# A change to a kernel

A Trainium2 kernel in Tile. Each change is traced through the code before it is run; then its result is given, and at the end why.

## The inputs

From the reference program:

~~~python
D_MODEL = 1024
BATCH = 1
SEQ = 256
DEPTH = 2
GRID_W = 64
CTX_LEN = 256
H_A = 4
DK_A = 128
DV_A = 128
CONV_K = 5
GDN_CHUNK = 64
HQ_B = 8
HKV_B = 2
GROUP_B = HQ_B // HKV_B
DH_B = 64
WINDOW = 128
WIN_BLOCK = 128
ROPE_BASE = 10000.0
H_C = 4
DK_C = 128
DV_C = 128
HGRN_CHUNK = 64
N_GROUPS = 4
EXPERTS_PER_GROUP = 8
N_EXPERTS = N_GROUPS * EXPERTS_PER_GROUP
TOP_K_IN_GROUP = 2
D_EXPERT = 512
MOE_BLOCK = 128
N_BRANCH = 3
DEEPNORM_ALPHA = (2 * DEPTH) ** 0.25
DEEPNORM_BETA = (8 * DEPTH) ** -0.25
LN_EPS = 1e-5
RMS_EPS = 1e-6
L2_EPS = 1e-6
MASK_VALUE = -1e30
F_FLOOR = 1e-30
A_QKV = 2 * H_A * DK_A + H_A * DV_A
IN_SIZES = (A_QKV, 2 * H_A, 2 * H_A, H_A * DV_A,
            HQ_B * DH_B, HKV_B * DH_B, HKV_B * DH_B,
            H_C * DK_C, 2 * H_C * DK_C, H_C * DV_C, H_C * DV_C,
            N_BRANCH * D_MODEL)
D_IN = sum(IN_SIZES)
IN_SPLIT_POINTS = tuple(int(v) for v in np.cumsum(IN_SIZES)[:-1])
F32 = jnp.float32
~~~

The reference program's inputs, by name, type and shape:

~~~text
x: float32 [1, 256, 1024]
c: float32 [1, 1024]
ctx: float32 [1, 256, 1024]
c_ctx: float32 [1024]
w_mod: float32 [2, 1024, 6144]
b_mod: float32 [2, 6144]
w_in: float32 [2, 1024, 8464]
conv_a: float32 [2, 5, 1536]
gdn_a_log: float32 [2, 2, 4]
gdn_dt_bias: float32 [2, 2, 4]
gdn_norm_w: float32 [2, 128]
attn_sink: float32 [2, 8]
hgrn_lb_logits: float32 [2, 2, 512]
hgrn_norm_w: float32 [2, 128]
w_branch_a: float32 [2, 512, 1024]
w_branch_b: float32 [2, 512, 1024]
w_branch_c: float32 [2, 512, 1024]
w_out: float32 [2, 1024, 1024]
ln1_g: float32 [2, 1024]
ln1_b: float32 [2, 1024]
ln2_g: float32 [2, 1024]
ln2_b: float32 [2, 1024]
w_group: float32 [2, 1024, 4]
b_group: float32 [2, 4]
w_router: float32 [2, 1024, 32]
b_router: float32 [2, 32]
w1: float32 [2, 32, 1024, 512]
w3: float32 [2, 32, 1024, 512]
w2: float32 [2, 32, 512, 1024]
~~~

## The kernel

This version passes the check below. Parts that the changes do not touch are left out, as marked.

~~~python
import math
from contextlib import ExitStack
import numpy as np
import concourse.bass as bass
import concourse.tile as tile
from concourse import mybir
from concourse.bass import ds
from concourse._compat import with_exitstack
F32 = mybir.dt.float32
F32R = mybir.dt.float32r
BF16 = mybir.dt.bfloat16
I32 = mybir.dt.int32
AF = mybir.ActivationFunctionType
OP = mybir.AluOpType
AX = mybir.AxisListType
PSUM = bass.MemoryType.PSUM
DRAM = bass.MemoryType.DRAM
P = 128
D = 1024
KD = D // P
T = 512
NB = T // P
CTX = 256
NLAYER = 2
NH = 4
HID = 512
NE = 32
NG = 4
EPG = 8
QKV = 1536
DIN = 8464
C_BETA = 1536
C_GA = 1552
C_BQ, C_BK, C_BV = 2064, 2576, 2704
C_CQ, C_CF, C_CI, C_CG = 2832, 3344, 4368, 4880
C_MG = 5392
ALPHA = (2 * NLAYER) ** 0.25
LN_EPS, RMS_EPS, L2_EPS = 1e-5, 1e-6, 1e-6
ORDER = ((0, 1, 2, 3), (1, 0, 3, 2))
LEVELS = (64, 32, 16, 8, 4, 2, 1)
RB = 64
N_CST = 5
CST_NAMES = ("ident", "ui", "li", "us", "ls")
# ... lines 44 to 48 left out
    lv = [(p // (2 * hb) == f // (2 * hb)) & (p // hb != f // hb) for hb in LEVELS[3:]] + [p == f]
# ... lines 50 to 63 left out
def backbone(ctx: ExitStack, tc: tile.TileContext, a, out, dbg=None, upto=None):
    nc = tc.nc
    dbg = dbg or {}
    def dump(name, src):
        if name in dbg:
            nc.sync.dma_start(dbg[name], src)
    const = ctx.enter_context(tc.tile_pool(name="const", bufs=1))
    wpool = ctx.enter_context(tc.tile_pool(name="wpool", bufs=4))
    dram = ctx.enter_context(tc.tile_pool(name="dscr", bufs=1, space=DRAM))
    psum = ctx.enter_context(tc.tile_pool(name="psum", bufs=1, space=PSUM))
    def ps_tile(shape, tag="mx", name="ps"):
        return psum.tile(shape, F32, tag=tag, name=name, bufs={"pj": 3, "mx": 4, "md": 1}[tag])
    mm = nc.tensor.matmul
    Q = [slice(32 * q, 32 * q + 32) for q in range(4)]
    cst = const.tile([P, N_CST, P], F32, name="cst")
    nc.sync.dma_start(cst, a["cst"])
    ident, ui, li, us, ls = [cst[:, i] for i in range(N_CST)]
    ones = const.tile([P, P], F32, name="ones")
    nc.vector.memset(ones, 1.0)
    X = const.tile([P, NB, D], F32, name="X")
    def transpose(o, i):
        nc.tensor.transpose(o, i, ident[:i.shape[0], :i.shape[0]])
    def rsqrt(pool, y, x, n, tag):
        t = pool.tile([P, n], F32, name="rq_t", tag="sm", bufs=6)
        h = pool.tile([P, n], F32, name="rq_h", tag="sm", bufs=6)
        nc.vector.tensor_scalar(y.bitcast(I32), x.bitcast(I32), 1, None, op0=OP.arith_shift_right)
        nc.vector.tensor_scalar(y.bitcast(I32), y.bitcast(I32), -1.0, float(0x5f3759df), op0=OP.mult, op1=OP.add)
        nc.vector.tensor_scalar(h, x, -0.5, None, op0=OP.mult)
        for _ in range(3):
            nc.vector.tensor_mul(t, y, y)
            nc.vector.tensor_mul(t, t, h)
            nc.vector.scalar_tensor_tensor(y, t, 1.5, y, op0=OP.add, op1=OP.mult)
    def bcast_rows(dst, src_row):
        nc.sync.dma_start(dst, src_row.partition_broadcast(P))
    def load_row(pool, name, src):
        t = pool.tile([P, D], F32, name=name)
        bcast_rows(t, src)
        return t
    def wtile(name="w"):
        return wpool.tile([P, 2048], F32, tag="hl", name=name)
    def rtile(name="raw"):
        return wpool.tile([P, 1024], F32, tag="raw", name=name)
    BOTH = (nc.gpsimd, nc.vector)
# ... lines 107 to 122 left out
    def col_load(src, c0, cn):
        return (lambda dst: nc.sync.dma_start(dst, src[:, c0:c0 + cn].rearrange("(k p) c -> p k c", p=P))), cn
    def cols_unit(src, c0, n, kt=KD, engines=(nc.gpsimd,)):
        w = 128
        return split_unit(kt, [[col_load(src, c, min(w, c0 + n - c))] for c in range(c0, c0 + n, w)], engines)
    work = []
    state = {"unit": None}
    def enqueue(name, prepare, computes):
        u = {"name": name, "prepare": prepare, "w": None}
        for i, f in enumerate(computes):
            work.append((u, i == 0, f))
    def prepared(u):
        if u["w"] is None:
            u["w"] = u["prepare"]()
        return u["w"]
    def fill(n=1):
        for _ in range(min(n, len(work))):
            u, first, f = work.pop(0)
            w = prepared(u)
            if first:
                nxt = next((x for x, _, _ in work if x is not u), None)
                if nxt is not None:
                    prepared(nxt)
            f(w)
            bg(2)
    def need(*names):
        while any(u["name"] in names for u, _, _ in work):
            fill()
    def mm3(ps, st, mv, kt):
        for k in range(kt):
            mm(ps, st[0](k), mv[0](k), start=(k == 0), stop=False)
            mm(ps, st[0](k), mv[1](k), start=False, stop=False)
            mm(ps, st[1](k), mv[0](k), start=False, stop=(k == kt - 1))
    modT = [const.tile([P, 6, 2, KD], F32, name=f"modT{i}") for i in range(NLAYER)]
    bmT = [const.tile([P, 6, KD], F32, name=f"bmT{i}") for i in range(NLAYER)]
    mod_d = [{v: dram.tile([2, D], F32, name=f"mod_d{i}_{v}") for v in (2, 5)} for i in range(NLAYER)]
    sT = const.tile([P, KD, 32], F32, name="sT")
    lnT = const.tile([P, 4, NLAYER, KD], F32, name="lnT")
    def mod_prepare():
        with tc.tile_pool(name="modp", bufs=1) as pool:
            r = pool.tile([4 * NLAYER * KD, P], F32, name="lnr")
# ... lines 164 to 168 left out
            r = pool.tile([16, P], F32, name="cr")
            nc.sync.dma_start(r[0:8], a["c_ctx"].rearrange("(k p) -> k p", p=P))
            nc.sync.dma_start(r[8:16], a["c"].rearrange("b (k p) -> (b k) p", p=P))
            th = pool.tile([16, P], F32, name="cth")
# ... lines 173 to 179 left out
            for i in range(NLAYER):
                b = pool.tile([6 * KD, P], F32, name="bm", tag="bm")
# ... lines 182 to 187 left out
    def mod_steps(l, v, ahead=0):
        hold = {}
        def load(k):
            if k < KD and k not in hold:
                hold[k] = rtile("wmod")
                nc.sync.dma_start(hold[k], a["w_mod"][l, k * P:(k + 1) * P, v * D:(v + 1) * D])
# ... lines 194 to 210 left out
        def finish():
            row = modp.tile([P, 256], F32, name="row", tag="row")
# ... lines 213 to 225 left out
    modp = ctx.enter_context(tc.tile_pool(name="modrow", bufs=1))
    background = []
    def bg(n):
        for _ in range(min(n, len(background))):
            background.pop(0)()
    def mod_rows(pool, l, v, streams):
        t = {s: pool.tile([P, D], F32, name=f"mrow{v}_{s}") for s in streams}
        for s in streams:
            bcast_rows(t[s], mod_d[l][v][s])
        return t
    lbD = dram.tile([2, 2, HID], F32, name="lbD")
    def lower_bounds(pool):
        lg = pool.tile([2, 3, HID], F32, name="lg")
        nc.sync.dma_start(lg[:, 0:2], a["hgrn_lb_logits"])
        nc.vector.tensor_max(lg[:, 2], lg[:, 0], lg[:, 1])
        for i in range(2):
            nc.vector.tensor_sub(lg[:, i], lg[:, i], lg[:, 2])
            nc.scalar.activation(lg[:, i], lg[:, i], AF.Exp)
        nc.vector.tensor_add(lg[:, 2], lg[:, 0], lg[:, 1])
        nc.vector.reciprocal(lg[:, 2], lg[:, 2])
        nc.vector.tensor_mul(lg[:, 0], lg[:, 1], lg[:, 2])
        nc.vector.tensor_scalar(lg[:, 1], lg[:, 0], -1.0, 1.0, op0=OP.mult, op1=OP.add)
        nc.scalar.dma_start(lbD.rearrange("x d h -> d x h"), lg[:, 0:2])
    def scale_shift(l, vsh, norm=None):
        sc, sh = modT[l][:, vsh + 1], modT[l][:, vsh]
        if norm is None:
            return sc, sh
        nl, i = norm
        t = const.tile([P, 2, 2, KD], F32, name=f"ss{l}_{vsh}")
        full = [P, 2, KD]
        nc.gpsimd.tensor_mul(t[:, 0], sc, lnT[:, i, nl][:, None, :].to_broadcast(full))
        nc.gpsimd.tensor_mul(t[:, 1], sc, lnT[:, i + 1, nl][:, None, :].to_broadcast(full))
        nc.gpsimd.tensor_add(t[:, 1], t[:, 1], sh)
        return t[:, 0], t[:, 1]
    def x_T(b0, nb, k):
        ps = ps_tile([P, 512])
        for b in range(nb):
            transpose(ps[:, b * P:(b + 1) * P], X[:, b0 + b, k * P:(k + 1) * P])
        return ps[:, :nb * P]
    def normalise(bs):
        n = len(bs)
        mv = const.tile([P, n, 2], F32, name="bmv", tag="bmv", bufs=2)
        ve, r = [const.tile([P, n], F32, name="bve", tag="bve", bufs=4) for _ in range(2)]
        for i, b in enumerate(bs):
            st = const.tile([P, 2, 6], F32, name="bst", tag="bst", bufs=2)
# ... lines 271 to 275 left out
        nm = const.tile([P, n], F32, name="bnm", tag="bve", bufs=4)
# ... lines 277 to 279 left out
    def affine(eng, b, g_row, b_row):
        eng.tensor_mul(X[:, b], X[:, b], g_row)
        eng.tensor_add(X[:, b], X[:, b], b_row)
# ... lines 283 to 290 left out
    for l in range(NLAYER):
        need_ctx = l < NLAYER - 1
        q0 = 0 if need_ctx else CTX
        blocks = range(q0 // P, NB)
        nq = T - q0
        yD = [dram.tile([HID, T], F32, name=f"yD{l}_{i}") for i in range(3)]
        gD = dram.tile([HID, T], F32, name=f"gaD{l}")
        cgD = dram.tile([HID, T], F32, name=f"gcD{l}")
        bD = dram.tile([768, T], F32, name=f"bD{l}")
        cqD = dram.tile([HID, T], F32, name=f"cqD{l}")
        cfD = dram.tile([T, 1024], F32, name=f"cfD{l}")
        ciD = dram.tile([T, HID], F32, name=f"ciD{l}")
        mgD = dram.tile([3 * D, T], F32, name=f"mgD{l}")
        aD = [[dram.tile([P, NH * P], F32, name=f"aD{l}_{d}_{c}") for c in range(NB)] for d in range(2)]
        proj = ExitStack()
        hpool = proj.enter_context(tc.tile_pool(name=f"hT{l}", bufs=1))
        stage = proj.enter_context(tc.tile_pool(name=f"stage{l}", bufs=3))
        hTr = hpool.tile([P, 2, KD, T], F32R, name="hT")
        ssc, ssh = scale_shift(l, 0, (l - 1, 2) if l else None)
        for s in range(2):
            for k in range(KD):
                tk = slice(s * CTX, s * CTX + CTX)
                ps = x_T(2 * s, 2, k)
                ht = stage.tile([P, CTX], F32, name="ht", tag="st")
# ... lines 315 to 318 left out
        def proj_T(unit, off, n, t0, ps):
            hr, lr = unit
            mm3(ps, (lambda k: hr[:, k, off:off + n], lambda k: lr[:, k, off:off + n]),
                (lambda k: hTr[:, 0, k, t0:], lambda k: hTr[:, 1, k, t0:]), KD)
        def proj_tok(unit, n, b, ps):
            hr, lr = unit
            tk = slice(b * P, (b + 1) * P)
            mm3(ps, (lambda k: hTr[:, 0, k, tk], lambda k: hTr[:, 1, k, tk]),
                (lambda k: hr[:, k, :n], lambda k: lr[:, k, :n]), KD)
        BULK = BOTH
        def bulk_T(name, col_units, dst, t0, silu=False):
            def compute(unit, off, r0):
                ps = ps_tile([P, T], "pj")
                proj_T(unit, off, P, t0, ps[:, t0:])
                st = stage.tile([P, T], F32, name="st", tag="st")
                if silu:
                    nc.scalar.activation(st[:, t0:], ps[:, t0:], AF.Tanh, scale=0.5)
                    nc.vector.scalar_tensor_tensor(st[:, t0:], st[:, t0:], 1.0, ps[:, t0:], op0=OP.add, op1=OP.mult)
                    nc.sync.dma_start(dst[r0:r0 + P, t0:], st[:, t0:])
                else:
                    nc.scalar.activation(st[:, t0:], ps[:, t0:], AF.Copy)
                    nc.scalar.dma_start(dst[r0:r0 + P, t0:], st[:, t0:])
# ... lines 341 to 344 left out
        def units(c0, n):
            return [[[(c, P)], [(c + P, P)]] for c in range(c0, c0 + n, 256)]
        def bulk_tok(name, c0, n, dst):
            def compute(unit, u, bp):
                ps = ps_tile([P, 512], "pj")
                for b in range(2):
                    proj_tok(unit, 256, bp + b, ps[:, b * 256:(b + 1) * 256])
                st = stage.tile([P, 2, 256], F32, name="st", tag="st")
                nc.scalar.activation(st, ps.rearrange("p (b c) -> p b c", b=2), AF.Copy)
                nc.scalar.dma_start(dst[bp * P:(bp + 2) * P, u:u + 256].rearrange("(b p) c -> p b c", p=P), st)
            for u in range(0, n, 256):
                enqueue(name, lambda u=u: cols_unit(a["w_in"][l], c0 + u, 256, KD, BULK),
                        [lambda w, u=u, bp=bp: compute(w, u, bp) for bp in (0, 2)])
        def enqueue_bulk():
            bulk_T("A2", units(C_GA, HID), gD, q0, silu=True)
            bulk_T("B", [[[(C_BQ + 64 * h, 64), (C_BQ + 256 + 64 * h, 64)] for h in (g, g + 1)] for g in (0, 2)], bD, q0)
            bulk_T("B", units(C_BK, 256), bD[HID:], 0)
            bulk_T("C", units(C_CQ, HID), cqD, q0, silu=True)
            bulk_tok("C", C_CF, 1024, cfD)
            bulk_tok("C", C_CI, HID, ciD)
            bulk_T("C2", units(C_CG, HID), cgD, q0, silu=True)
            bulk_T("M", units(C_MG, 3 * D), mgD, q0)
        A = ExitStack()
        pa = A.enter_context(tc.tile_pool(name=f"A{l}", bufs=1))
        def tmp(shape, name="t", dt=F32):
            return pa.tile(shape, dt, name=name, tag="t", bufs=8)
        kT = pa.tile([P, NH, T], F32, name="kT")
        qT = pa.tile([P, NH, T], F32, name="qT")
        ktok = pa.tile([P, NB, NH, P], F32, name="ktok")
        vn = pa.tile([P, NB, NH, P], F32, name="vn")
        Pm = pa.tile([P, 32, P], F32, name="Pm")
        oaccs = {}
        S = pa.tile([P, 2, NH, P], F32, name="S")
        cw = pa.tile([P, 5, 12], F32, name="cw")
        nwA = pa.tile([P, 1], F32, name="nwA")
        ssk = pa.tile([P, NB, NH], F32, name="ssk")
        ssq = pa.tile([P, NB, NH], F32, name="ssq")
        nrm = pa.tile([P, NB, NH], F32, name="nrm")
        beta = pa.tile([P, 2, NB, NH], F32, name="beta")
        gg = pa.tile([P, 2, NB, NH], F32, name="gg")
        s1 = pa.tile([P, 2, NB, NH], F32, name="s1")
        s2 = pa.tile([P, 2, NB, NH], F32, name="s2")
        e3 = pa.tile([P, 3, 2, NB, NH], F32, name="e3")
        neg = pa.tile([P, 2, NB, NH], F32, name="neg")
# ... lines 389 to 395 left out
        def small_gates(unit):
# ... lines 397 to 407 left out
            al = pa.tile([P, 2, NH], F32, name="al")
            db = pa.tile([P, 2, NH], F32, name="db")
# ... lines 410 to 414 left out
            z, y, s, w, q = [pa.tile(n32, F32, name="sg", tag="sm", bufs=6) for _ in range(5)]
# ... lines 416 to 437 left out
        def key_scalars():
            n16 = [P, NB, NH]
            t = pa.tile(n16, F32, name="kn", tag="sm", bufs=6)
            nc.vector.tensor_scalar(t, ssk, L2_EPS, None, op0=OP.add)
            r = pa.tile(n16, F32, name="kr", tag="sm", bufs=6)
            rsqrt(pa, r.rearrange("p b h -> p (b h)"), t.rearrange("p b h -> p (b h)"), 16, "k")
            nc.vector.tensor_mul(nrm, t, r)
            nc.vector.reciprocal(r, t)
            nc.vector.tensor_mul(s1, beta, r[:, None].to_broadcast([P, 2, NB, NH]))
            nc.vector.tensor_mul(s2, s1, e3[:, 1])
        tails = []
        def flush():
            while tails:
                tails.pop(0)()
        def conv_group(unit, off, j):
# ... lines 453 to 459 left out
            rp = pa.tile([P, 2, CTX + 4], F32, name="rp", tag="rp", bufs=2)
# ... lines 461 to 497 left out
        def conv_unit(j):
            enqueue("A", lambda: cols_unit(a["w_in"][l], j * P, 256, KD, (nc.vector,) if j < 8 else (nc.gpsimd,)),
                    [lambda w: conv_group(w, 0, j), lambda w: conv_group(w, P, j + 1)])
# ... lines 501 to 512 left out
        def uc(d, c, h=0):
            return d * 16 + c * 4 + h
        flush()
        def chunk_decay(d, c):
            G = tmp([P, NH, P])
            for h in range(NH):
                nc.gpsimd.tensor_scalar(G[:, h], (ui, li)[d], gg[:, d, c, h:h + 1], None, op0=OP.mult)
            ps = ps_tile([P, NH, P])
            mm(ps, (ls, us)[d], G, start=True, stop=True)
            E = tmp([P, NH, P])
            nc.scalar.activation(E, ps, AF.Exp)
            return E
        E_next = chunk_decay(0, 0)
        for c in range(NB):
# ... lines 527 to 537 left out
            for d in range(2):
                E = E_next
# ... lines 540 to 553 left out
        def sv(shape, name):
            return pa.tile(shape, F32, name=name, tag="sv", bufs=4)
        FW, BW = slice(0, 16), slice(16, 32)
# ... lines 557 to 580 left out
        w32 = pa.tile([P, 16, 32], F32, name="w32")
# ... lines 582 to 604 left out
        L_, R_ = slice(0, 32), slice(32, 64)
# ... lines 606 to 616 left out
        HA, HB = slice(0, 64), slice(64, 128)
# ... lines 618 to 635 left out
        def finish_a(s):
# ... lines 637 to 640 left out
            sso = pa.tile(n8, F32, name="sso", tag="sm", bufs=6)
# ... lines 642 to 645 left out
            t = pa.tile(n8, F32, name="on", tag="sm", bufs=6)
            nc.vector.tensor_scalar(t, ssq[:, bs], RMS_EPS * P, RMS_EPS * P * L2_EPS, op0=OP.mult, op1=OP.add)
            nc.vector.scalar_tensor_tensor(t, sso, 1.0 / P, t, op0=OP.mult, op1=OP.add)
            r = pa.tile(n8, F32, name="onr", tag="sm", bufs=6)
            rsqrt(pa, r.rearrange("p b h -> p (b h)"), t.rearrange("p b h -> p (b h)"), 2 * NH, "o")
            fill()
            for h in range(NH):
# ... lines 653 to 659 left out
                nc.vector.scalar_tensor_tensor(gt, ps.rearrange("p b t -> p (b t)"), nwA, gt, op0=OP.mult, op1=OP.mult)
                nc.scalar.dma_start(yD[0][h * P:(h + 1) * P, tk], gt)
        seen = set()
        def load_at(st):
            cs = [(d, ORDER[d][st]) for d in range(2)]
            t = sv([P, 2, NH, P], "at")
            for d, c in cs:
                if c * P >= q0:
                    nc.sync.dma_start(t[:, d], aD[d][c].rearrange("p (h i) -> p h i", h=NH))
            return t
        at_next = load_at(0)
        for st in range(NB):
# ... lines 672 to 676 left out
            if outp and st // 2 not in oaccs:
                oaccs[st // 2] = pa.tile([P, 2, NH, P], F32, name="oacc", tag="oacc", bufs=1)
            oc = lambda c: oaccs[c // 2][:, c % 2]
            R = [None, None]
# ... lines 681 to 749 left out
        CI = ExitStack()
        pci = CI.enter_context(tc.tile_pool(name=f"CI{l}", bufs=1))
        lf = pci.tile([P, NB, 1024], F32, name="lf")
        kf = pci.tile([P, NB, 1024], F32, name="kf")
        vC = pci.tile([P, NB, NH, P], F32, name="vC")
        B = ExitStack()
        pb = B.enter_context(tc.tile_pool(name=f"B{l}", bufs=1))
        sink = pb.tile([P, 8], F32, name="sink")
        bcast_rows(sink, a["attn_sink"][l])
        vT = pb.tile([P, T], F32, name="vT")
        nc.sync.dma_start(vT, bD[HID + P:HID + 2 * P])
        qk = pb.tile([P, 5, T], F32, name="qk")
        nc.sync.dma_start(qk[:, 0:4, q0:], bD[0:HID, q0:].rearrange("(g p) t -> p g t", p=P))
        nc.sync.dma_start(qk[:, 4], bD[HID:HID + P])
        rope = pb.tile([P, 2, CTX], F32, name="rope")
        nc.sync.dma_start(rope, a["rope"])
        win = pb.tile([P, 2, CTX], F32, name="win")
# ... lines 767 to 789 left out
        def log_gates():
            for h in range(NH):
                for d in range(2):
                    lv = lf[:, :, d * HID + h * P:d * HID + (h + 1) * P]
                    with tc.issue_after(act[-1].ins):
                        act.append(nc.scalar.activation(lv, lv, AF.Ln))
        vtok = pb.tile([P, NB, P], F32, name="vtok")
        ps = ps_tile([P, NB, P])
# ... lines 798 to 800 left out
        rot = pb.tile([P, 5, CTX], F32, name="rot")
        lat = qk[:, :, CTX:]
        bc5 = [P, 5, CTX]
        nc.vector.stream_shuffle(rot, lat, [(i + 16) % 32 for i in range(32)])
        nc.gpsimd.tensor_mul(rot, rot, rope[:, 1][:, None, :].to_broadcast(bc5))
        nc.vector.tensor_mul(lat, lat, rope[:, 0][:, None, :].to_broadcast(bc5))
        nc.vector.tensor_add(lat, lat, rot)
        yB = pb.tile([P, 4, T], F32, name="yB")
        act = []
        def scores(qb, g):
# ... lines 811 to 813 left out
            for u in range(2):
                hu = slice(64 * u, 64 * u + 64)
                mm(pss[u][:, :n], qk[hu, g, qb * P:(qb + 1) * P], qk[hu, 4, :n], start=True, stop=True)
            sm = pb.tile([P, 4, 2], F32, name="sm", tag="sm", bufs=4)
            mx, ngm, es, den = [sm[:, i] for i in range(4)]
            p = pb.tile([P, 2, 512], F32, name="p", tag="p", bufs=3)
            for u in range(2):
                if nk == 4:
                    nc.vector.tensor_add(pss[u][:, CTX:], pss[u][:, CTX:], win[:, qb - 2])
                nc.vector.tensor_reduce(mx[:, u:u + 1], pss[u][:, :n], axis=AX.X, op=OP.max)
            nc.vector.scalar_tensor_tensor(mx, mx, 0.125, sink[:, g::4], op0=OP.mult, op1=OP.max)
            nc.vector.tensor_scalar(ngm, mx, -1.0, None, op0=OP.mult)
            nc.vector.tensor_sub(es, sink[:, g::4], mx)
            def exps():
                for u in range(2):
                    nc.scalar.activation(p[:, u, :n], pss[u][:, :n], AF.Exp, scale=0.125, bias=ngm[:, u:u + 1],
                                         accum_out=den[:, u:u + 1])
                act.append(nc.scalar.activation(es, es, AF.Exp))
# ... lines 832 to 841 left out
        def weights_T(qb, p):
            nk = 2 if qb < 2 else 4
            pT = pb.tile([P, 2, NB, P], F32, name="pT", tag="pT", bufs=2)
            for u in range(2):
                pt = ps_tile([P, NB, P])
                for b in range(nk):
                    transpose(pt[:, b], p[:, u, b * P:(b + 1) * P])
                nc.scalar.activation(pT[:, u, :nk], pt[:, :nk], AF.Copy)
            return pT
        def outputs(qb, g, pT):
            nk = 2 if qb < 2 else 4
            yp = ps_tile([P, P], "pj")
            for b in range(nk):
                for u in range(2):
                    hu = slice(64 * u, 64 * u + 64)
                    mm(yp[hu], vtok[:, b, hu], pT[:, u, b], start=(b == 0), stop=(b == nk - 1))
            nc.vector.tensor_copy(yB[:, g, qb * P:(qb + 1) * P], yp)
# ... lines 859 to 881 left out
        C = ExitStack()
        pc = C.enter_context(tc.tile_pool(name=f"C{l}", bufs=1))
        nwC = pc.tile([P, 1], F32, name="nwC")
        lvm = pc.tile([P, 5, 32], I32, name="lvm")
# ... lines 886 to 888 left out
        def ct(shape, name, bufs=2):
            return pc.tile(shape, F32, name=name, tag=name, bufs=bufs)
        b0 = blocks[0]
        nblk = len(blocks)
        heads = {}
        def head_begin(h):
            H = heads[h] = {}
            hs = slice(h * P, (h + 1) * P)
            H["qc"] = ct([P, T], "qc", 3)
            nc.sync.dma_start(H["qc"][:, q0:], cqD[hs, q0:])
            bc, kt, qd = H["bc"], H["kt"], H["qd"] = [ct([P, 2, T], x) for x in ("bc", "kt", "qd")]
            cols = [slice(d * HID + h * P, d * HID + (h + 1) * P) for d in range(2)]
            for d in range(2):
                ps = ps_tile([P, NB, P])
# ... lines 903 to 910 left out
            for d in range(2):
                ps = ps_tile([P, NB, P])
                for c in range(NB):
                    mm(ps[:, c], (ls, us)[d], lf[:, c, cols[d]], start=True, stop=True)
                es = ct([P, NB, P], "es")
                nc.scalar.activation(es, ps, AF.Exp)
                nc.gpsimd.tensor_mul(kf[:, :, cols[d]], kf[:, :, cols[d]], es)
            nc.scalar.activation(qd, bc, AF.Exp)
            el = H["el"] = pc.tile([P, 2, NB], F32, name="el", tag="sm", bufs=6)
            for d in range(2):
                nc.vector.tensor_copy(el[:, d], qd[:, d, (P - 1 if d == 0 else 0)::P])
            nc.gpsimd.tensor_mul(qd[:, :, q0:], qd[:, :, q0:],
                                 H["qc"][:, q0:][:, None, :].to_broadcast([P, 2, nq]))
        def head_states(h):
            H = heads[h]
# ... lines 926 to 939 left out
        def halves(t, hb):
            return t[:, q0:].rearrange("p (n s w) -> p n s w", s=2, w=hb)
        def level_decays(h, i):
            H = heads[h]
            E = H["E", i] = ct([P, 2, T], "E", 3)
# ... lines 945 to 949 left out
            bf, bb = halves(H["bc"][:, 0], hb), halves(H["bc"][:, 1], hb)
            rf = bf[:, :, 0, hb - 1:hb].to_broadcast(sh)
            rb = bb[:, :, 1, 0:1].to_broadcast(sh)
            EL, ER = halves(E[:, 0], hb), halves(E[:, 1], hb)
            nc.vector.tensor_sub(EL[:, :, 0], rf, bf[:, :, 0])
# ... lines 955 to 958 left out
        def level_products(h, i):
            H = heads[h]
            E = H["E", i]
            hb = (LEVELS + (0,))[i]
            right = H["qc"]
            if hb:
                right = E[:, 1]
                nc.gpsimd.tensor_mul(E[:, 1, q0:], E[:, 1, q0:], H["qc"][:, q0:])
                EL = halves(E[:, 0], hb)
                for s in range(2):
                    nc.vector.tensor_mul(EL[:, :, s], EL[:, :, s], halves(H["kt"][:, s], hb)[:, :, s])
            if i == 0:
                ps = H["far"] = ps_tile([P, NB, P])
                for c in blocks:
                    tk = slice(c * P, (c + 1) * P)
                    mm(ps[:, c], E[:, 0, tk], right[:, tk], start=True, stop=True)
                return
            if i > 1:
                ps = H["near", i] = ps_tile([P, NB, 32])
            for c in blocks:
                for q in range(4):
                    tk, tq = [slice(c * P + 32 * x, c * P + 32 * x + 32) for x in (q, q ^ 1 if i == 1 else q)]
                    dst = H["far"][Q[q], c, Q[q ^ 1]] if i == 1 else ps[Q[q], c]
                    mm(dst, E[:, 0, tk], right[:, tq], start=True, stop=True)
        def level_select(h, i):
            H = heads[h]
            if i == 1:
                H["at"] = ct([P, NB, P], "at")
                nc.scalar.activation(H["at"][:, b0:], H["far"][:, b0:], AF.Copy)
            elif i == 2:
                H["ad"] = ct([P, NB, 32], "ad")
                nc.vector.tensor_copy(H["ad"][:, b0:], H["near", i][:, b0:])
            elif i:
                nc.vector.copy_predicated(H["ad"][:, b0:], lvm[:, i - 3][:, None, :].to_broadcast([P, nblk, 32]),
                                          H["near", i][:, b0:])
            if i == len(LEVELS):
                for q in range(4):
                    nc.gpsimd.tensor_copy(H["at"][Q[q], b0:, Q[q]], H["ad"][Q[q], b0:])
        def head_out(h):
            H = heads[h]
            po = H["po"] = ps_tile([P, NB, P])
            for c in blocks:
                tk = slice(c * P, (c + 1) * P)
                adds = [(H["qd"][:, d, tk], H["Sc"][:, d, ORDER[d].index(c) - 1])
                        for d in range(2) if ORDER[d].index(c)]
                mm(po[:, c], H["at"][:, c], vC[:, c, h], start=True, stop=not adds)
                for i, (x, y) in enumerate(adds):
                    mm(po[:, c], x, y, start=False, stop=(i == len(adds) - 1))
            sm = pc.tile([P, NB], F32, name="smc", tag="sm", bufs=6)
            yn = H["yn"] = ct([P, NB, P], "es")
            for c in blocks:
                nc.scalar.activation(yn[:, c], po[:, c], AF.Square, accum_out=sm[:, c:c + 1])
            nc.vector.tensor_scalar(sm[:, b0:], sm[:, b0:], 1.0 / P, 4.0 * RMS_EPS, op0=OP.mult, op1=OP.add)
            r = pc.tile([P, NB], F32, name="rc", tag="sm", bufs=6)
            rsqrt(pc, r[:, b0:], sm[:, b0:], nblk, "c")
            for c in blocks:
                nc.vector.tensor_scalar(yn[:, c], po[:, c], r[:, c:c + 1], None, op0=OP.mult)
        def head_store(h):
            H = heads.pop(h)
            ps = ps_tile([P, NB, P])
            for c in blocks:
                transpose(ps[:, c], H["yn"][:, c])
            nc.vector.scalar_tensor_tensor(H["gt"][:, q0:], ps.rearrange("p b t -> p (b t)")[:, q0:], nwC,
                                           H["gt"][:, q0:], op0=OP.mult, op1=OP.mult)
            nc.scalar.dma_start(yD[2][h * P:(h + 1) * P, q0:], H["gt"][:, q0:])
# ... lines 1024 to 1056 left out
        M = ExitStack()
        pm = M.enter_context(tc.tile_pool(name=f"M{l}", bufs=1, side="right"))
        mgr = pm.tile([P, 2, KD, nq], F32R, name="mg")
# ... lines 1060 to 1063 left out
        Y_ = ExitStack()
        py = Y_.enter_context(tc.tile_pool(name=f"Y{l}", bufs=1, side="right"))
        ys_ = []
        for br in range(3):
            yr = py.tile([P, 2, NH, nq], F32R, name=f"y{br}")
            for g in range(0, NH, 2):
                y = py.tile([P, 2, nq], F32, name="y", tag="y", bufs=1)
# ... lines 1071 to 1074 left out
        def branch_unit(br, u):
            w = a["w_branch_" + "abc"[br]][l]
            if br != 1:
                return cols_unit(w, u * 256, 256, 4, BOTH)
            def load(c0):
                def f(dst):
                    for half in range(2):
                        nc.sync.dma_start(dst[64 * half:64 * half + 64],
                                          w[256 * half:256 * half + 256, c0:c0 + P].rearrange("(g p) c -> p g c", p=64))
                return f
            return split_unit(4, [[(load(c), P)] for c in (u * 256, u * 256 + P)], BOTH)
        acc = {}
        def branch_compute(w, br, u, o):
            hr, lr = w
            cg = 2 * u + o
            if br == 0:
                acc[cg] = py.tile([P, nq], F32, name="acc", tag="acc", bufs=4)
# ... lines 1092 to 1094 left out
            gt = pm.tile([P, nq], F32, name="gt", tag="gt", bufs=3)
# ... lines 1096 to 1115 left out
        need("M")
        bg(len(background))
        proj.close()
        dump(f"Y{l}", None)
        need("Y")
        Y_.close()
        Z_ = ExitStack()
        pz = Z_.enter_context(tc.tile_pool(name=f"Z{l}", bufs=1, side="right"))
# ... lines 1124 to 1126 left out
        W_ = ExitStack()
        pw = W_.enter_context(tc.tile_pool(name=f"pw{l}", bufs=1))
        wr = pw.tile([P, KD, NG + NE], F32, name="wr")
        nc.sync.dma_start(wr[:, :, 0:NG], a["w_group"][l].rearrange("(k p) c -> p k c", p=P))
        nc.sync.dma_start(wr[:, :, NG:], a["w_router"][l].rearrange("(k p) c -> p k c", p=P))
        br_ = pw.tile([P, NG + NE], F32, name="br_")
        bcast_rows(br_[:, 0:NG], a["b_group"][l])
        bcast_rows(br_[:, NG:], a["b_router"][l])
        QT = 256
        ns = 2 * nq
        nqt = ns // QT
        nxs = 0
        NEW = 6 if need_ctx else 9
        ew = W_.enter_context(tc.tile_pool(name=f"ew{l}", bufs=NEW))
# ... lines 1141 to 1155 left out
        def load_piece(slot):
            i = queue[0]
            if i >= 6 * NE:
                return
            queue[0] += 1
            pieces[i] = fetch(i // 6, i % 6, slot())
            slots[i] = slot
        def reload(e):
            for i in range(6 * e, 6 * e + 6):
                if i in slots:
                    load_piece(slots[i])
        ew_slot = lambda: [ew.tile([P, 2048], F32, name="we", tag="w")]
        hl_slot = lambda: [wtile("we")]
        raw_slot = lambda: [rtile("we") for _ in range(2)]
        def out_compute(w, u, bp):
            hr, lr = w
            cs = slice(u * 256, (u + 1) * 256)
            ps = ps_tile([P, 2, 256], "pj")
            for i in range(2):
                tk = slice((bp + i) * P - q0, (bp + i + 1) * P - q0)
                mm3(ps[:, i], (lambda k: mgr[:, 0, k, tk], lambda k: mgr[:, 1, k, tk]),
                    (lambda k: hr[:, k], lambda k: lr[:, k]), KD)
            t = pz.tile([P, 2, 256], F32, name="ot", tag="ot", bufs=3)
            nc.vector.scalar_tensor_tensor(t, ps, 0.5, g1[bp // 2][:, cs][:, None, :].to_broadcast([P, 2, 256]),
                                           op0=OP.mult, op1=OP.mult)
            nc.vector.scalar_tensor_tensor(X[:, bp:bp + 2, cs], X[:, bp:bp + 2, cs], ALPHA, t,
# ... lines 1182 to 1205 left out
        nb = nt // P
        b0 = q0 // P
        E_ = ExitStack()
        pe = E_.enter_context(tc.tile_pool(name=f"E{l}", bufs=1, side="right"))
        XS = pe.tile([P, KD, ns + RB], F32, name="XS")
# ... lines 1211 to 1215 left out
        wgt = pe.tile([P, 2, nb], F32, name="wgt")
        pos = pe.tile([P, 2, nb], F32, name="pos")
        posi = pe.tile([P, 2, nb], I32, name="posi")
        cnt_i = pe.tile([1, 2, NE], I32, name="cnt_i")
        def block_pool(stack, bufs):
            return stack.enter_context(tc.tile_pool(name=f"px{l}_{bufs}", bufs=bufs, side="right"))
        px = block_pool(E_, 2) if nqt <= 2 else None
        R_ = ExitStack()
        pr = R_.enter_context(tc.tile_pool(name=f"R{l}", bufs=1, side="right"))
        io = pr.tile([P, QT], F32, name="io")
        nc.gpsimd.iota(io, pattern=[[1, QT]], base=0, channel_multiplier=0, allow_small_or_imprecise_dtypes=True)
        qoff = pr.tile([P, nqt], F32, name="qoff")
        nc.gpsimd.iota(qoff, pattern=[[QT, nqt]], base=0, channel_multiplier=0, allow_small_or_imprecise_dtypes=True)
        rk = pr.tile([P, NE], F32, name="rk")
        nc.gpsimd.tensor_scalar(rk, io[:, :NE], -1.0, 100.0, op0=OP.mult, op1=OP.add)
        b16 = pr.tile([P, 2, P], BF16, name="b16")
        nc.gpsimd.tensor_copy(b16[:, 0], us)
# ... lines 1233 to 1235 left out
        def half_tile(dt, name):
            return pr.tile([P, nt], dt, name=name, tag="h", bufs=2 * KD)
        h2T = [half_tile(F32, "h2T") for _ in range(KD)]
        lg = pr.tile([P, nb, NG + NE], F32, name="lg")
        for s in streams:
            for k in range(KD):
                tk = slice(s * CTX - q0, s * CTX - q0 + CTX)
                nc.scalar.activation(h2T[k][:, tk], x_T(2 * s, 2, k), AF.Identity, bias=ssh[:, s, k:k + 1],
                                     scale=ssc[:, s, k:k + 1])
            lgp = ps_tile([P, 2, NG + NE])
            for i in range(2):
                b = 2 * s - b0 + i
                for k in range(KD):
                    mm(lgp[:, i], h2T[k][:, b * P:(b + 1) * P], wr[:, k], start=(k == 0), stop=(k == KD - 1))
            nc.vector.tensor_add(lg[:, 2 * s - b0:2 * s - b0 + 2], lgp,
                                 br_[:, None, :].to_broadcast([P, 2, NG + NE]))
            bg(4)
        h2r = []
        for k in range(KD):
            ps = ps_tile([P, nb, P])
            for b in range(nb):
                transpose(ps[:, b], h2T[k][:, b * P:(b + 1) * P])
            hi, lo = [half_tile(F32R, x).rearrange("p (b c) -> p b c", b=nb) for x in ("h2hi", "h2lo")]
            nc.scalar.activation(hi, ps, AF.Copy)
            nc.vector.tensor_sub(lo, ps, hi)
            h2r.append((hi, lo))
        def first_max(vals, n, oh, m):
            shp = [P, nb, n]
            eq = pr.tile(shp, F32, name="eq", tag="eq", bufs=2)
            mx = pr.tile([P, nb], F32, name="mxi", tag="sm", bufs=8)
            nc.vector.tensor_reduce(m, vals, axis=AX.X, op=OP.max)
            nc.vector.tensor_tensor(eq, vals, m[:, :, None].to_broadcast(shp), OP.is_equal)
            nc.vector.tensor_mul(eq, eq, rk[:, None, :n].to_broadcast(shp))
            nc.vector.tensor_reduce(mx, eq, axis=AX.X, op=OP.max)
            nc.vector.tensor_tensor(oh, eq, mx[:, :, None].to_broadcast(shp), OP.is_equal)
        def sml(name):
            return pr.tile([P, nb], F32, name=name, tag="sm", bufs=8)
        ohg = pr.tile([P, nb, NG], F32, name="ohg")
        gm, gw, m1, m2 = [pr.tile([P, nb], F32, name=n) for n in ("gm", "gw", "m1", "m2")]
        first_max(lg[:, :, 0:NG], NG, ohg, gm)
        s4 = [P, nb, NG, EPG]
        ml = pr.tile([P, nb, NE], F32, name="ml")
        ml4 = ml.rearrange("p b (g e) -> p b g e", g=NG)
        pen = pr.tile([P, nb, NG], F32, name="pen")
        nc.vector.tensor_scalar(pen, ohg, 1.0, 1e30, op0=OP.subtract, op1=OP.mult)
        nc.vector.tensor_mul(ml4, lg[:, :, NG:].rearrange("p b (g e) -> p b g e", g=NG),
                             ohg[:, :, :, None].to_broadcast(s4))
        nc.vector.tensor_add(ml4, ml4, pen[:, :, :, None].to_broadcast(s4))
        oh = [pr.tile([P, nb, NE], F32, name=f"oh{i}") for i in range(2)]
        first_max(ml, NE, oh[0], m1)
        nc.vector.scalar_tensor_tensor(ml, oh[0], -3e30, ml, op0=OP.mult, op1=OP.add)
        first_max(ml, NE, oh[1], m2)
        asg = pr.tile([P, nb, NE], BF16, name="asg")
        nc.vector.tensor_add(asg, oh[0], oh[1])
        prk = ps_tile([P, nb, NE])
        for b in range(nb):
            for bb in range(b):
                mm(prk[:, b], b16[:, 1], asg[:, bb], start=(bb == 0), stop=False)
            mm(prk[:, b], b16[:, 0], asg[:, b], start=(b == 0), stop=True)
        pct = ps_tile([P, 2, NE])
        for b in range(nb):
            mm(pct[:, 0], b16[:, 1], asg[:, b], start=(b == 0), stop=(b == nb - 1))
        pcc = ps_tile([NE, 1])
        for b in range(nb):
            mm(pcc, asg[:, b], b16[:, 1, 0:1], start=(b == 0), stop=(b == nb - 1))
        ccol = pr.tile([NE, P], F32, name="ccol")
        nc.vector.tensor_copy(ccol, pcc.to_broadcast([NE, P]))
        mm(pct[:, 1], ccol, us[:NE, :NE], start=True, stop=True)
        cs_ = pr.tile([P, 2, NE], F32, name="cs_")
        nc.vector.tensor_copy(cs_, pct)
        nc.vector.tensor_copy(cnt_i, cs_[0:1])
        pall = pr.tile([P, nb, NE], F32, name="pall")
        nc.vector.tensor_add(pall, prk, cs_[:, 1][:, None, :].to_broadcast([P, nb, NE]))
        for i in range(2):
            nc.vector.tensor_mul(oh[i], oh[i], pall)
            nc.vector.tensor_reduce(pos[:, i], oh[i], axis=AX.X, op=OP.add)
        nc.vector.tensor_copy(posi, pos)
        bg(4)
        posq = pr.tile([P, 2, nb, nqt], F32, name="posq")
        nc.vector.tensor_sub(posq, pos[:, :, :, None].to_broadcast([P, 2, nb, nqt]),
                             qoff[:, None, None, :].to_broadcast([P, 2, nb, nqt]))
        def permute(q):
            on = pr.tile([P, nb, QT], F32R, name="on", tag="on", bufs=2)
            for b in range(nb):
                o1 = pr.tile([P, QT], F32, name="o1", tag="o1", bufs=2)
                nc.vector.tensor_scalar(o1, io, posq[:, 0, b, q:q + 1], None, op0=OP.is_equal)
                nc.vector.scalar_tensor_tensor(on[:, b], io, posq[:, 1, b, q:q + 1], o1, op0=OP.is_equal, op1=OP.add)
            for kp in range(0, KD, 2):
                ps = ps_tile([P, 2, QT], "pj")
                for i in range(2):
                    for b in range(nb):
                        for x in range(2):
                            mm(ps[:, i], h2r[kp + i][x][:, b], on[:, b], start=(b == 0 and x == 0),
                               stop=(b == nb - 1 and x == 1))
                sl = slice(q * QT, (q + 1) * QT)
                if kp % 4:
                    nc.vector.tensor_copy(XS[:, kp:kp + 2, sl], ps)
# ... lines 1333 to 1339 left out
        eg = pr.tile([P, nb, NG], F32, name="eg")
        nc.vector.tensor_sub(eg, lg[:, :, 0:NG], gm[:, :, None].to_broadcast([P, nb, NG]))
        nc.scalar.activation(eg, eg, AF.Exp)
        nc.vector.tensor_reduce(gw, eg, axis=AX.X, op=OP.add)
# ... lines 1344 to 1351 left out
        WHY = "a slot is counted once, so start and count stay within the slots"
        ysD = dram.tile([ns + RB, D], F32, name=f"ysD{l}")
# ... lines 1354 to 1356 left out
        def expert_block(px, e, off, piece=None, rb=RB):
# ... lines 1358 to 1361 left out
            nj = HID // P // ng
            grp = [slice(g * rb, (g + 1) * rb) for g in range(ng)]
            if isinstance(off, int):
                xt = XS[:, :, off:off + rb]
            else:
                xt = px.tile([P, KD, RB], F32, name="xt")[:, :, :rb]
                nc.vector.tensor_copy(xt, XS[:, :, ds(off, rb)])
            ph = ps_tile([P, 2, nj * P])
            for i, w in enumerate((w1, w3)):
                for k in range(KD):
                    for g in range(ng):
                        mm(ph[grp[g], i], xt[:, k], w(k, g * nj * P, nj * P),
                           start=(k == 0), stop=(k == KD - 1), tile_position=(0, g * rb))
            hd = px.tile([P, 256], F32, name="hd")[:, :nj * P]
            nc.scalar.activation(hd, ph[:, 0], AF.Silu)
# ... lines 1377 to 1380 left out
            hh = px.tile([P, 2, P], F32, name="hh")[:, :nj]
# ... lines 1382 to 1384 left out
            for f in range(ng):
                for j in range(nj):
                    k = nj * f + j
                    for g in range(ng):
                        mm(py[grp[g]], hh[:, j, grp[f]], w2(k, g * nd, nd), start=(k == 0), stop=(k == 3),
                           tile_position=(0, g * rb))
            yo = px.tile([P, 512], F32, name="yo")[:, :nd]
            nc.scalar.activation(yo, py, AF.Copy)
            nc.gpsimd.dma_start(ysD[ds(off, rb)].rearrange("s (g c) -> g s c", g=ng), yo)
        def counted(i, e, top):
            return nc.values_load(cnt_i[0:1, i, e:e + 1], min_val=0, max_val=top, skip_runtime_bounds_check_because=WHY)
        def more(i):
            return nc.s_assert_within(i, 0, ns, skip_runtime_bounds_check_because=WHY)
# ... lines 1398 to 1405 left out
        reload(0)
        bg(4)
        for q in range(1, nqt):
            permute(q)
        bg(len(background))
        dump(f"XS{l}", XS)
        R_.close()
        NE2 = 3
        ew2 = E_.enter_context(tc.tile_pool(name=f"ew2{l}", bufs=NE2, side="right"))
        px = px or block_pool(E_, 2)
        ew2_slot = lambda: [ew2.tile([P, 2048], F32, name="we", tag="w")]
        def streamed(e):
            t = ew2_slot()
            last = [None, None]
            def piece(j):
                if last[0] != j:
                    last[:] = [j, fetch(e, j, t)]
                return last[1]
            return piece
# ... lines 1425 to 1428 left out
        for _ in range(NE2):
            load_piece(ew2_slot)
        for e in range(1, NE):
            cnt, off = counted(0, e, nt), counted(1, e, ns)
            with tc.If(cnt > RB // 2) as large:
# ... lines 1434 to 1444 left out
        F_ = ExitStack()
        pf = F_.enter_context(tc.tile_pool(name=f"F{l}", bufs=1))
        g2 = mod_rows(pf, l, 5, streams)
        yg = {}
        for b in range(nb):
            for i in range(2):
                t = yg[b, i] = pf.tile([P, D], F32, name="yg", tag="yg", bufs=2 * nb)
                nc.gpsimd.indirect_dma_start(out=t, out_offset=None, in_=ysD,
                                             in_offset=bass.IndirectOffsetOnAxis(ap=posi[:, i, b:b + 1], axis=0))
        for b in range(nb):
            y0, y1 = yg[b, 0], yg[b, 1]
            nc.scalar.activation(y0, y0, AF.Copy, scale=wgt[:, 0, b:b + 1])
            nc.vector.scalar_tensor_tensor(y0, y1, wgt[:, 1, b:b + 1], y0, op0=OP.mult, op1=OP.add)
            (nc.vector if b == nb - 1 else nc.gpsimd).tensor_mul(y0, y0, g2[(b0 + b) // 2])
            nc.vector.scalar_tensor_tensor(X[:, b0 + b], X[:, b0 + b], ALPHA, y0, op0=OP.mult, op1=OP.add)
            if b % 2:
                normalise([b0 + b - 1, b0 + b])
        if l == NLAYER - 1:
            lng, lnb = load_row(pf, "lng2", a["ln2_g"][l]), load_row(pf, "lnb2", a["ln2_b"][l])
            for b in range(nb):
                affine(nc.vector, b0 + b, lng, lnb)
                nc.sync.dma_start(out[0, b * P:(b + 1) * P], X[:, b0 + b])
        F_.close()
        E_.close()
# ... lines 1469 to 1471 left out
INPUTS = ["x", "c", "ctx", "c_ctx", "w_mod", "b_mod", "w_in", "conv_a", "gdn_a_log", "gdn_dt_bias", "gdn_norm_w",
          "attn_sink", "hgrn_lb_logits", "hgrn_norm_w", "w_branch_a", "w_branch_b", "w_branch_c", "w_out",
          "ln1_g", "ln1_b", "ln2_g", "ln2_b", "w_group", "b_group", "w_router", "b_router", "w1", "w3", "w2"]
def kernel(**inputs):
# ... lines 1476 to 1480 left out
    aps = {k.split("_", 1)[1]: nc.dram_tensor(k, v.shape, mybir.dt.from_np(v.dtype), kind="ExternalInput").ap()
           for k, v in arrays.items()}
    out = nc.dram_tensor("out_0", (1, 256, D), F32, kind="ExternalOutput").ap()
# ... lines 1484 to 1488 left out
~~~

## The check

Each version is built for the chip and then run in the instruction-level simulator with its race detector on. The run must end, and the outputs must be finite and agree with the reference within bounds. A version can fail by a data race, a semaphore race, a deadlock, NaN or inf, wrong values, a read of memory that it has not written, or a refusal by the build. The simulator fills memory that was never written with NaN and refuses most reads of bytes that still belong to an earlier tile. Tile gives a tile its slot at its first write; tiles of one tag take their slots in the order in which the code first writes them, while other ready work may be reordered; a deadlock over slots is found when the kernel is built.

## Change 1, to the kernel above

~~~diff
--- before.py
+++ after.py
@@ -1242,13 +1242,23 @@
                 tk = slice(s * CTX - q0, s * CTX - q0 + CTX)
                 nc.scalar.activation(h2T[k][:, tk], x_T(2 * s, 2, k), AF.Identity, bias=ssh[:, s, k:k + 1],
                                      scale=ssc[:, s, k:k + 1])
-            lgp = ps_tile([P, 2, NG + NE])
+            lT = ps_tile([P, CTX])
+            tk = slice(s * CTX - q0, s * CTX - q0 + CTX)
+            for k in range(KD):
+                mm(lT[64 * (k % 2):64 * (k % 2) + NG + NE], wr[:, k], h2T[k][:, tk], start=(k < 2), stop=(k >= KD - 2),
+                   tile_position=(0, 64 * (k % 2)))
+            ls_ = pr.tile([P, CTX], F32, name="ls", tag="o1", bufs=2)
+            for x in range(2):
+                xs = slice(64 * x, 64 * x + NG + NE)
+                nc.vector.tensor_copy(ls_[xs], lT[xs])
+            lgp = ps_tile([P, 2, 2, 64])
             for i in range(2):
-                b = 2 * s - b0 + i
-                for k in range(KD):
-                    mm(lgp[:, i], h2T[k][:, b * P:(b + 1) * P], wr[:, k], start=(k == 0), stop=(k == KD - 1))
-            nc.vector.tensor_add(lg[:, 2 * s - b0:2 * s - b0 + 2], lgp,
-                                 br_[:, None, :].to_broadcast([P, 2, NG + NE]))
+                for x in range(2):
+                    xs = slice(64 * x, 64 * x + NG + NE)
+                    nc.tensor.transpose(lgp[:, i, x, :NG + NE], ls_[xs, i * P:(i + 1) * P], ident[xs, xs])
+            lv = lg[:, 2 * s - b0:2 * s - b0 + 2]
+            nc.vector.tensor_add(lv, lgp[:, :, 0, :NG + NE], br_[:, None, :].to_broadcast([P, 2, NG + NE]))
+            nc.vector.tensor_add(lv, lv, lgp[:, :, 1, :NG + NE])
             bg(4)
         h2r = []
         for k in range(KD):
@@ -1310,7 +1320,6 @@
             nc.vector.tensor_mul(oh[i], oh[i], pall)
             nc.vector.tensor_reduce(pos[:, i], oh[i], axis=AX.X, op=OP.add)
         nc.vector.tensor_copy(posi, pos)
-        bg(4)
         posq = pr.tile([P, 2, nb, nqt], F32, name="posq")
         nc.vector.tensor_sub(posq, pos[:, :, :, None].to_broadcast([P, 2, nb, nqt]),
                              qoff[:, None, None, :].to_broadcast([P, 2, nb, nqt]))
~~~

### Trace

1. The diff, hunk by hunk.
- Hunk 1: the router logits change from token-stationary matmuls into `lgp` [P, 2, 36] to weight-stationary matmuls into a new PSUM tile `lT` [P, 256], tag "mx". Even k writes partitions 0:36, odd k writes 64:100. A new SBUF tile `ls_` [P, 256], tag "o1", bufs=2 in pool `pr`, takes two VectorE copies. A new `lgp` [P, 2, 2, 64], tag "mx", takes four PE transposes using `ident[xs, xs]`. Two `tensor_add` write `lv`, a view of `lg`. No explicit semaphores.
- Hunk 2: one `bg(4)` after `tensor_copy(posi, pos)` is removed.

2. Shapes of the new matmuls. `NG + NE` = 36. `wr[:, k]` is [128, 36] and stationary. `h2T[k][:, tk]` is [128, 256] and moving. The output is [36, 256] fp32, 1024 bytes per partition, inside one 2 KiB bank. The definition of `streams` is left out. The activation above forms the same `tk`. With q0 = 0, s=0 gives 0:256 and s=1 gives 256:512. With q0 = 256, s=1 gives 0:256. Each slice is written by `nc.scalar.activation(h2T[k][:, tk], ...)` in the same trip of s, before the read.

3. Accumulation flags. Do the two interleaved groups clear each other's bits?
- k=0: partitions 0:36, start, position (0,0).
- k=1: partitions 64:100, start, position (0,64).
- k=4: 0:36, neither flag.
- k=6: 0:36, stop. k=7: 64:100, stop.

The Trainium skill, "PSUM — Partial Sum Buffer", states that a first matmul clears the bank only on the quadrants it writes, ⌈M/32⌉·32 partitions from the output's start. With M=36 that is 64 partitions: 0–63 for even k and 64–127 for odd k. The ranges are disjoint, so k=1 leaves the bits set by k=0 intact. Each group sums four k.

4. Do these matmuls collide in the bank of `lT`? Both operands span partitions 0–127, so the row position is 0 throughout. Only the column tile differs, and its value 64 matches the output start partition 64. Different column tiles write disjoint partitions of the bank, which the hardware permits.

5. The copies. `tensor_copy(ls_[xs], lT[xs])` reads 0:36 and 64:100 over all 256 columns, exactly what step 3 wrote. Partitions 36:64 and 100:128 are never read. Input and output start on the same partition, 0 or 64. There is one PSUM input and an fp32 SBUF output, legal for VectorE. Tile orders these reads after the matmuls on the same tile.

6. Slot of `ls_`. Tag "o1" in `permute` is [P, QT] = [128, 256] fp32 with bufs=2, the same size, so the tag does not grow. At most two `ls_` tiles exist (s=0, 1). Their last readers are the transposes, which depend on nothing in `permute`. The first `o1` in `permute(0)` is written later in code order and needs only their release. No slot cycle forms here.

7. PSUM slots, tag "mx", 4 slots. Per stream: eight `x_T` tiles, each released by its activation, then `lT`, released by the two copies, then `lgp`, released by the two adds. `lgp` is 2·2·64·4 = 1024 bytes, one bank. Every release depends only on work written earlier in the code, so the chain drains.

8. The transposes, values and legality. For (i, x):
- (0,0): reads `ls_[0:36, 0:128]`, writes `lgp` columns 0:36.
- (0,1): reads `ls_[64:100, 0:128]`, writes columns 64:100.
- (1,0): reads `ls_[0:36, 128:256]`, writes columns 128:164.
- (1,1): reads `ls_[64:100, 128:256]`, writes columns 192:228.

Each output is [128, 36] on partitions 0–127. `ident[64:100, 64:100]` is a diagonal block of the identity, so it is a 36×36 identity starting on partition 64, like the data. The column ranges are disjoint and nothing accumulates, so bits cleared by a later transpose do no harm to the data.

9. The transposes, bank access. Do two row tiles write one bank at once? The contraction is 36 rows. For x=0 both operands start on partition 0. For x=1 both start on partition 64. The Trainium skill, "TensorE: Matmul & The Clock Gate", states that the row position follows the start partition of the SBUF operands, and that matmuls in distinct row groups run concurrently, starting a few nanoseconds apart. Program order on TensorE fixes the order of start and end and does not keep them from overlapping. So x=0 occupies rows 0–63 and x=1 rows 64–127, and the inner loop issues them back to back: 0, 64, 0, 64.

All four write the single tile `lgp`, one bank, on all four quadrants. The Trainium skill, "PSUM — Partial Sum Buffer", states that different row tiles cannot access one bank at the same time, that software must synchronise them, and that such a pair raises the collision error at four or more fp32 columns. These write 36 columns each.

10. What stands between them? Tile serialises same-bank accesses of two different engines, and gives two TensorE instructions queue order only. The input dependencies do not separate them. (0,1) waits for the second VectorE copy, not for (0,0) to complete. (1,0) has both its inputs ready by then and follows (0,1) with no wait at all, as does (1,1) after (1,0). No line adds a dependency. In `scores`, the operands `qk[hu, ...]` at rows 0 and 64 write `pss[u]`, indexed by u; its allocation is left out. Here x indexes columns within one tile. The pair is an unordered write into one bank × quadrant from two row tiles, first met in layer 0 at the first stream.

11. The adds. The first reads `lgp[:, :, 0, :36]` (PSUM) and `br_` (SBUF). The second reads `lv` (SBUF) and `lgp[:, :, 1, :36]`. Each has one PSUM input and reads only written columns. `lv` covers blocks 0:2 and 2:4 for b0 = 0, and 0:2 for s=1, b0 = 2. Index i maps to tokens `i*P` of the stream, as before. The sum is bias plus even k plus odd k, equal to the old sum up to rounding. Tile tracks the read-after-write on `lg`.

12. Hunk 2. `bg` pops queued closures and carries no waits of its own. The closures skipped here are run by the later `bg(4)` after `reload(0)` or by `bg(len(background))` before `R_.close()`. What is queued is left out. On the printed lines only the issue point moves, and the order of the queue stays.

13. Weighing. Flags, shapes, initialised reads and slots close in steps 2–8 and 11–12. The one open fault is in steps 9–10: transposes from rows 0 and 64 write the bank of `lgp` with queue order only, and the missing dependency holds on every schedule. Operand legality gave no ground for a refusal at build time. Wrong logits would follow only after the conflict. The forecast is a PSUM bank conflict, reported as a data race at the new `nc.tensor.transpose` lines.

Verdict before the run: it fails with a data race (chance of passing: 17 in 100).

### Result

The version failed with a data race.

~~~text
PsumBankConflict: PSUM bank conflict (core 0): PE WRITE(ps_7678) and the earlier PE WRITE(ps_7678) both use PSUM bank 1, partitions 0-31, and nothing orders them: the earlier instruction is PE instruction #4196 and engine PE is only synchronized with PE instructions through #4195. PSUM collision: two Tensor Engine matmuls from different row tiles (stationary operands at SBUF partitions 0 and 64, tiling mode 64x128) write the same PSUM bank quadrant (partitions 0-127 and 0-127) without ordering. The PE array runs different row tiles of one tiling mode concurrently; on trn2 this is NRT error 1004 (PSUM_COLLISION) at 4 or more fp32 columns per matmul and silently wrong sums at 1-2 columns.
Prior Instruction I-7679 :  PE Matmult wait:S[DVE_49]>=1082 out=[dt.float32@ps_7678_set:[[256, 128], [1, 36]]] in=[dt.float32@cst_66_set:[[640, 36], [1, 36]], dt.float32@ls_7675_set:[[256, 36], [1, 128]]] start_tensor_calc=True stop_tensor_calc=True is_transpose=True tile_size=(64, 128) tile_position=(0, 0) 
Current Instruction I-7680 :  PE Matmult wait:S[DVE_49]>=1083 out=[dt.float32@ps_7678_set+64:[[256, 128], [1, 36]]] in=[dt.float32@cst_66_set+41024:[[640, 36], [1, 36]], dt.float32@ls_7675_set+16384:[[256, 36], [1, 128]]] start_tensor_calc=True stop_tensor_calc=True is_transpose=True tile_size=(64, 128) tile_position=(64, 0) 
~~~

## Trying a fix

Steps 9 and 10 found this fault. I-7679 and I-7680 are transposes (0,0) and (0,1), with row positions 0 and 64. Both write `ps_7678`, which is `lgp` in bank 1, the second at element 64. The waits for `DVE_49` at 1082 and 1083 cover the copies. A bank for each x cures it.

~~~diff
--- before.py
+++ after.py
@@ -1252,12 +1252,12 @@
                 xs = slice(64 * x, 64 * x + NG + NE)
                 nc.vector.tensor_copy(ls_[xs], lT[xs])
-            lgp = ps_tile([P, 2, 2, 64])
+            lgp = [ps_tile([P, 2, NG + NE]) for _ in range(2)]
             for i in range(2):
                 for x in range(2):
                     xs = slice(64 * x, 64 * x + NG + NE)
-                    nc.tensor.transpose(lgp[:, i, x, :NG + NE], ls_[xs, i * P:(i + 1) * P], ident[xs, xs])
+                    nc.tensor.transpose(lgp[x][:, i], ls_[xs, i * P:(i + 1) * P], ident[xs, xs])
             lv = lg[:, 2 * s - b0:2 * s - b0 + 2]
-            nc.vector.tensor_add(lv, lgp[:, :, 0, :NG + NE], br_[:, None, :].to_broadcast([P, 2, NG + NE]))
-            nc.vector.tensor_add(lv, lv, lgp[:, :, 1, :NG + NE])
+            nc.vector.tensor_add(lv, lgp[0], br_[:, None, :].to_broadcast([P, 2, NG + NE]))
+            nc.vector.tensor_add(lv, lv, lgp[1])
             bg(4)
         h2r = []
~~~

Each x now has its own PSUM tile of 2·36·4 = 288 bytes, padded to one bank, so rows 0 and 64 never write one bank together. Both tiles are live at once within the four "mx" slots. Each is released by its own add, which waits for its transposes, so reuse in the next stream is ordered. What remains is a later fault that the stop hid, such as a changed expert choice from rounding; that seems unlikely. Chance of passing: 88 in 100.

The patched version passed the check.

The run confirms that a PSUM tile for each x, `lgp[0]` and `lgp[1]`, cures the conflict in the simulator; the patched version was not run on a chip. The two row tiles may still overlap, now in different banks, and no ordering is added. The price is a second "mx" slot out of four for each stream. The rest of the change stays, but neither hunk was tested alone.

## Why change 1 failed

The rule is the one in step 9: TensorE writes from different row tiles of one tiling mode must not meet in one bank × quadrant without synchronisation. Before the change, the router matmuls into `lgp` contracted over all 128 partitions, so they had one row tile and queue order was enough. At 36 columns a chip would raise error 1004 whenever the two overlap (not run on a chip).

The trace in hindsight. The forecast was right. Step 9 decided it, by placing the transposes in row tiles 0 and 64 over one bank, and step 10 described the reported pair. The later pairs in step 10 were not reported, since the check stopped at the first. "First met in layer 0 at the first stream" is likely, but the message names neither. Step 2 rested on the left-out `streams`, step 12 on left-out queue contents, and the `scores` comparison on the left-out allocation of `pss`. The patched version keeps the interleaved groups of steps 3–4, each on 36 output partitions, unchanged and passes, which bears them out in the simulator. It also keeps the `bg(4)` of step 12 removed.

To carry over. When a change feeds TensorE matmuls or transposes from operand slices that start on different SBUF partitions, check whether their outputs share a PSUM bank quadrant. Queue order does not separate row tiles of one tiling mode, and disjoint columns within one tile do not help.
